# Hybrid block: windowed pooling, gated attention, and routed mixture of experts

A Trainium2 kernel in raw Bass, and a series of changes to it. Each change is traced through the code, then its result is given.

Twelve weight blocks stream from HBM into five `raw` buffers on the sync queue. For each block the scalar engine writes a first part into one of two `w_hi` buffers, the vector engine writes the remainder into `w_lo`, and the tensor engine forms each product from three matmuls on these parts. After the q, k and v projections, a static loop over twenty `UNITS` interleaves pooling, gates, up-projections and six attention steps, with unit results alternating between `bank[6]` and `bank[7]`. An output projection, a router and a run-time loop over pairs of expert items follow. All ordering between queues is by hand-written semaphores: `s_load`, `s_hi` and `s_lo` follow a weight block, `s_unit`, `s_ev` and `s_ga` follow a unit, and `used(b)` names the count after which block `b` is no longer read.

## The inputs

The reference program's inputs, by name, type and shape:

~~~text
x: float32 [1, 256, 1024]
norm1_g: float32 [1, 1024]
w_in: float32 [1, 1024, 4096]
q_norm_g: float32 [1, 64]
k_norm_g: float32 [1, 64]
w_pool_grp: float32 [1, 4, 128, 128]
pool_scale: float32 [1, 512]
w_pool_up: float32 [1, 512, 1024]
w_attn_up: float32 [1, 512, 1024]
w_out: float32 [1, 1024, 1024]
norm2_g: float32 [1, 1024]
w_router: float32 [1, 1024, 32]
b_router: float32 [1, 32]
w_gate_up: float32 [1, 32, 1024, 2048]
b_gate_up: float32 [1, 32, 2048]
w_down: float32 [1, 32, 1024, 1024]
b_down: float32 [1, 32, 1024]
~~~

## The kernel

This version passes the check below. Parts that the changes do not touch are left out, as marked.

~~~python
from contextlib import ExitStack
import concourse.bass as bass
from concourse import mybir
P = 128
ALU = mybir.AluOpType
ACT = mybir.ActivationFunctionType
F32 = mybir.dt.float32
F32R = mybir.dt.float32r
BF16 = mybir.dt.bfloat16
I32 = mybir.dt.int32
U32 = mybir.dt.uint32
AX_X = mybir.AxisListType.X
WINDOWS = (2, 4, 8, 16)
TOP_K = 4
LIMIT = 7.0
ALPHA = 1.702
EPS = 1e-6
FAR = 1000.0
MASKED = -1.0e30
def hybrid_block_kernel(nc, x, norm1_g, w_in, q_norm_g, k_norm_g, w_pool_grp, pool_scale, w_pool_up,
                        w_attn_up, w_out, norm2_g, w_router, b_router, w_gate_up, b_gate_up, w_down,
                        b_down, out):
    D = x.shape[2]
    S = x.shape[1]
    T = S // P
    KD = D // P
    E = w_router.shape[2]
    HD = q_norm_g.shape[1]
    HEADS = w_attn_up.shape[1] // HD
    PAIRS = HEADS // 2
    G = len(WINDOWS)
    BLK = 512
    FH = D // 2
    SLOTS = 64
    MAX_OVER = S * TOP_K // SLOTS
    ITEMS = E + MAX_OVER
    COLS = ITEMS + 2
    NSLOT = 2 * KD
    NDOWN = KD // 2
    PAD = max(WINDOWS)
    EARLY = 5
# ... lines 42 to 45 left out
    with ExitStack() as ctx:
        def sb(name, shape, dt=F32):
            return ctx.enter_context(nc.sbuf_tensor(name, shape, dt))
        def sem(name):
            return ctx.enter_context(nc.semaphore(name))
# ... lines 51 to 71 left out
        def carve(area, lo, *dims, dt=F32):
            n = 1
            for d in dims:
                n *= d
            words = n if dt in (F32, I32, U32) else n // 2
            v = area[:, lo:lo + words]
            if dt != F32:
                v = v.bitcast(dt)
            if len(dims) == 2:
                v = v.rearrange("p (a b) -> p a b", b=dims[1])
            if len(dims) == 3:
                v = v.rearrange("p (a b c) -> p a b c", b=dims[1], c=dims[2])
            return v
        NRAW, NHI, BW = 5, 2, KD * BLK
        HI_AT, PR_AT = 6, 5
        def buffer(name, at, dt):
            return nc.alloc_sbuf_tensor_at(name, [P, BW], dt, offset=ring_at + at * BW * 4)
# ... lines 89 to 107 left out
        UW = PAD + S
# ... lines 109 to 156 left out
        glu = carve(area_x, 0, FH)
        lin = carve(area_x, 512, FH)
        sig = carve(area_x, 1024, FH)
        actT = carve(area_x, 1536, FH // P, P)
        bank = [ctx.enter_context(nc.psum_tensor(f"bank{i}", [P, 512], F32)) for i in range(8)]
        acc, (glu_b, lin_b, y_b, t_b) = bank[0:4], bank[4:8]
        s_x = [sem(f"x_loaded{t}") for t in range(T)]
        s_small, s_rw = sem("small_loaded"), sem("gains_loaded")
        s_bias = sem("biases_loaded")
        BLOCKS = ["q", "k", "v", "u", "gp0", "gp1", "pool_up", "ga0", "ga1", "attn_up", "out0", "out1"]
        s_load = {n: sem(f"{n}_loaded") for n in BLOCKS}
        s_q2 = sem("q_second_half_loaded")
        s_hi, s_lo = sem("first_parts_done"), sem("rests_done")
        s_unit, s_ev, s_ga = sem("unit_done"), sem("unit_evacuated"), sem("attn_gate_ready")
        s_sigp, s_half, s_mf, s_mhi = sem("pool_gate_ready"), sem("mix_hi"), sem("merged_sum"), sem("merged_hi")
        s_const = sem("constants_done")
        s_pool = sem("pool_order")
        s_dve, s_dve2 = sem("dve_order"), sem("dve_loop_order")
        s_act = sem("act_order")
        s_sumsq, s_mean, s_rstd = sem("sumsq_done"), sem("mean_done"), sem("rstd_done")
        s_xn, s_xT, s_hTh, s_hT = sem("xn_ready"), sem("x_transposed"), sem("hT_hi"), sem("hT_ready")
        s_rows, s_cols = sem("rows_transposed"), sem("cols_ready")
        s_proj = sem("projected")
# ... lines 180 to 182 left out
        s_z, s_ln, s_sp = sem("scores_done"), sem("ln_done"), sem("softplus_done")
        s_acc, s_prob, s_o = sem("logprob_done"), sem("prob_done"), sem("attn_done")
        s_oh, s_oT, s_mrg = sem("attnT_hi"), sem("attnT_ready"), sem("merged_ready")
        s_wo, s_x1, s_hn = sem("out_proj_done"), sem("x1_ready"), sem("hn_ready")
        s_hnT, s_hT2, s_hT3 = sem("x1_transposed"), sem("router_in_by_dve"), sem("router_in_by_act")
        s_lgT, s_lgTs, s_lg = sem("logitsT_done"), sem("logitsT_ready"), sem("logits_done")
        s_soft, s_softe = sem("softmax_in"), sem("softmax_exp")
        s_sel, s_cnt = sem("selection_ready"), sem("ranks_done")
        s_p1, s_rest, s_parts = sem("part_cast"), sem("rest_ready"), sem("parts_ready")
        s_tab, s_tabv = sem("table_matmuls"), sem("table_steps")
        s_bready = sem("biases_split")
        s_table, s_ids = sem("pairs_counted"), sem("experts_listed")
        s_sela, s_selb = sem("selector_a_ready"), sem("selector_b_ready")
        s_gl = [sem(f"gate_loaded{i}") for i in range(NSLOT)]
        s_dl = [sem(f"down_loaded{i}") for i in range(NDOWN)]
        s_gu, s_du = sem("gate_slots_used"), sem("down_slots_used")
        s_sr, s_glu, s_sig = sem("swiglu_read"), sem("glu_ready"), sem("sigmoid_ready")
# ... lines 200 to 208 left out
        NROWS = ROW_K + 1
        UNITS = [("u", 0), ("u", 1), ("gp0", 0), ("gp0", 1), ("mix", 0), ("mix", 1), ("gp1", 0), ("gp1", 1)] \
            + [("pool_up", j) for j in range(4)] + [("ga0", 0), ("ga0", 1), ("ga1", 0), ("ga1", 1)] \
            + [("attn_up", j) for j in range(4)]
        STEP = {0: 0, 1: 1, 2: 2, 3: 3, 6: 4, 7: 5}
        def used(b):
            return {0: (s_proj, 2), 1: (s_proj, 4), 2: (s_proj, 6), 3: (s_unit, 2), 4: (s_unit, 4), 5: (s_unit, 8),
                    6: (s_unit, 12), 7: (s_unit, 14), 8: (s_unit, 16), 9: (s_unit, 20), 10: (s_wo, 2),
                    11: (s_wo, 4)}[b]
        HI_OF = {3: 5, 6: 6, 8: 7, 12: 8, 14: 9, 16: 10}
        BOTH, ONE, TWO = slice(0, 2), slice(0, 1), slice(1, 2)
        LO_OF = {3: (5, BOTH), 6: (6, BOTH), 9: (7, ONE), 10: (7, TWO), 12: (8, BOTH), 14: (9, BOTH),
                 16: (10, ONE), 17: (10, TWO)}
        def pieces(b):
            n = 4 if b == 0 else 2
            before = 0 if b == 0 else 4 + 2 * (b - 1)
            return [(i * BW // n, BW // n, before + i + 1) for i in range(n)]
        def unit_wait(eng, n):
            if UNITS[n][0].startswith("ga"):
                eng.wait_ge(s_ga, n - 11)
            else:
                eng.wait_ge(s_ev, n + 1 if n < 12 else n - 3)
        def head_bank(h):
            return 2 * (h // 2 % 3) + h % 2
        SLOT = ((4, 5, 6, 7, 8, 9, 10, 11), (0, 1, 12, 13, 2, 3, 14, 15))
        @block.sync
        def _(sp):
            for t in range(T):
                sp.dma_start(x_sb[:, t], x_t[:, t]).then_inc(s_x[t], 16)
            def load_block(b):
                n = BLOCKS[b]
                if b >= NRAW:
                    sp.wait_ge(*used(b - NRAW))
                if n in col_of:
                    src = w_in_b[col_of[n]]
                elif n.startswith("out"):
                    src = w_out[0].rearrange("(k p) (b n) -> b p k n", p=P, n=BLK)[int(n[3])]
                else:
                    src = {"pool_up": w_pool_up, "attn_up": w_attn_up}[n][0].rearrange("(k p) n -> p k n", p=P)
                dst = raw[b % NRAW][:].rearrange("p (k n) -> p k n", n=src.shape[2])
                if b == 0:
                    for half, loaded in ((slice(0, KD // 2), s_load[n]), (slice(KD // 2, KD), s_q2)):
                        sp.dma_start(dst[:, half, :], src[:, half, :]).then_inc(loaded, 16)
                else:
                    sp.dma_start(dst, src).then_inc(s_load[n], 16)
            for r, src in ((ROW_G1, norm1_g), (ROW_G2, norm2_g), (ROW_PS, pool_scale)):
                n = src.shape[1] // P
                sp.dma_start(rows[r:r + n, :], src[0].rearrange("(k p) -> k p", p=P)).then_inc(s_rw, 16)
            load_block(0)
            sp.dma_start(grp_w, w_pool_grp[0].rearrange("g c d -> c g d")).then_inc(s_small, 16)
            for b in range(1, NRAW):
                load_block(b)
            sp.dma_start(router_w[:], w_router[0].rearrange("(k p) e -> p k e", p=P)).then_inc(s_small, 16)
            sp.dma_start(router_b[:], b_router[0:1, :].to_broadcast([P, E])).then_inc(s_small, 16)
            for b in range(NRAW, len(BLOCKS)):
                if b == 10:
                    sp.wait_ge(s_o, HEADS)
                    sp.dma_start(stage_up, b_gate_up[0]).then_inc(s_bias, 16)
                    sp.dma_start(stage_down, b_down[0]).then_inc(s_bias, 16)
                load_block(b)
            def load_gate(e, half, c):
                s = SLOT[half][c]
                sp.dma_start(gate_ring[:, s, :], w_gate_up[0, e, c * P:(c + 1) * P, :]).then_inc(s_gl[s], 16)
            def load_gate_at(e, half, c):
                s = SLOT[half][c]
                sp.dma_start(gate_ring[:, s, :],
                             w_gate_up[0, bass.ds(e, 1), c * P:(c + 1) * P, :].rearrange("a p n -> (a p) n")) \
                  .then_inc(s_gl[s], 16)
            def load_down(e, c):
                sp.dma_start(down_ring[:, c], w_down[0, e, 2 * c * P:2 * (c + 1) * P, :]
                             .rearrange("(k p) n -> p k n", p=P)).then_inc(s_dl[c], 16)
            def down_src(e, c):
                return w_down[0, bass.ds(e, 1), 2 * c * P:2 * (c + 1) * P, :] \
                    .rearrange("a (k p) n -> p (a k) n", p=P)
            for c in range(KD):
                if c % 2 == 0:
                    sp.wait_ge(*used((7, 8, 9, 9)[c // 2]))
                load_gate(0, 0, c)
            for c in range(KD):
                if c % 4 == 0:
                    sp.wait_ge(*used((10, 11)[c // 4]))
# ... lines 290 to 323 left out
        def _(pool):
            order = [0]
            def link(ins):
                order[0] += 1
                ins.then_inc(s_pool, 1)
                pool.wait_ge(s_pool, order[0])
            consts = [0]
            def const(ins):
                consts[0] += 1
                ins.then_inc(s_const, 1)
                pool.wait_ge(s_const, consts[0])
            def select(view, compare, fill, mult=1, step=-1, base=0, n=P):
                return nc.gpsimd.affine_select(out=view, in_=view, compare_op=compare, fill=fill, base=base,
                                               pattern=[[step, n]], channel_multiplier=mult)
            def power(dst, src, n):
                return nc.gpsimd.tensor_tensor(dst, src, tiny[:, 62:63].to_broadcast([P, n]), ALU.pow)
            link(nc.gpsimd.memset(ident[:], 0.0))
            const(select(ident[:], ALU.not_equal, 1.0))
            link(nc.gpsimd.memset(tiny[:, 62:63], -0.5))
            pool.wait_ge(s_mean, 1)
            power(tiny[:, 4:6], tiny[:, 2:4], T).then_inc(s_rstd, 1)
            pool.wait_ge(s_rstd, 1)
            link(nc.gpsimd.memset(mask_bf, 0.0))
            const(select(mask_bf, ALU.is_gt, MASKED, mult=-1, step=1))
# ... lines 348 to 361 left out
            const(nc.gpsimd.iota(item_table[:], pattern=[[1, COLS + 2]], base=0, channel_multiplier=0))
            pool.wait_ge(s_xT, 1)
            nc.gpsimd.memset(kz, 0.0).then_inc(s_kz0, 1)
            pool.wait_ge(s_kz0, 1)
            for n in range(2):
                pool.wait_ge(s_mean, 2 + n)
                power(tiny[:, 16 + 16 * n:32 + 16 * n], tiny[:, 16 + 16 * n:32 + 16 * n], 2 * HEADS) \
                    .then_inc(s_rstd, 1)
                pool.wait_ge(s_rstd, 2 + n)
            pool.wait_ge(s_mean, 4)
            power(tiny[:, 4:6], tiny[:, 2:4], T).then_inc(s_rstd, 1)
            pool.wait_ge(s_rstd, 4)
            pool.wait_ge(s_wo, 2 * T)
            pool.wait_ge(s_bready, 1)
            const(nc.gpsimd.iota(r_iota, pattern=[[1, E]], base=0, channel_multiplier=0,
                                 allow_small_or_imprecise_dtypes=True))
            const(nc.gpsimd.iota(o_j, pattern=[[1, MAX_OVER]], base=0, channel_multiplier=0,
                                 allow_small_or_imprecise_dtypes=True))
            const(nc.gpsimd.iota(o_e, pattern=[[0, 1]], base=0, channel_multiplier=1,
                                 allow_small_or_imprecise_dtypes=True))
            const(nc.gpsimd.memset(o_neg, -1.0))
            const(nc.gpsimd.memset(place_T, 0.0))
            nc.gpsimd.memset(y_pair, 0.0).then_inc(s_y, 1)
            pool.wait_ge(s_y, 1)
            for t in range(T):
                pool.wait_ge(s_p1, T + t + 1)
                nc.gpsimd.tensor_tensor(parts[:, t, 2 * D:3 * D], rest[:, t], parts[:, t, D:2 * D], ALU.subtract) \
                    .then_inc(s_parts, 1)
                pool.wait_ge(s_parts, t + 1)
        N_CONST = 17
        @block.scalar
        def _(act):
            for r, src in ((ROW_Q, q_norm_g), (ROW_K, k_norm_g)):
                for half in range(2):
                    act.dma_start(rows[r:r + 1, half * HD:(half + 1) * HD], src).then_inc(s_rw, 16)
            for t in range(T):
                act.wait_ge(s_x[t], 16)
                last = nc.scalar.activation(hT.rearrange("p a b -> p (a b)")[:, t * D:(t + 1) * D], x_sb[:, t],
                                            ACT.Square, accum_out=tiny[:, t:t + 1])
            last.then_inc(s_sumsq, 1)
            def split(b, which=slice(0, None)):
                if b >= NHI:
                    act.wait_ge(*used(b - NHI))
                for lo, n, number in pieces(b)[which]:
                    act.wait_ge(s_q2 if b == 0 and number > 2 else s_load[BLOCKS[b]], 16)
                    nc.scalar.activation(w_hi[b % NHI][:, lo:lo + n], raw[b % NRAW][:, lo:lo + n], ACT.Copy) \
                        .then_inc(s_hi, 1)
            split(0, slice(0, 2))
            act.wait_ge(s_cols, 1)
            act.wait_ge(s_xT, 1)
            act.wait_ge(s_mean, 1)
            for k in range(KD):
                if k == KD // 2:
                    split(0, slice(2, 3))
                nc.scalar.activation(act_in[:, 0, k, :], bank[k // 2][:, (k % 2) * S:(k % 2 + 1) * S], ACT.Copy,
                                     scale=cols[:, ROW_G1 + k:ROW_G1 + k + 1]).then_inc(s_hTh, 1)
            split(0, slice(3, 4))
            split(1)
            for n in range(2):
                for t in range(T):
# ... lines 422 to 424 left out
                    nc.scalar.activation(squares[:, t], bank[2 * n + t][:], ACT.Square).then_inc(s_sumsq, 1)
                split(2 + n)
            for t in range(T):
                act.wait_ge(s_proj, 5 + t)
                nc.scalar.activation(vn[:, t], bank[4 + t][:], ACT.Copy).then_inc(s_vn, 1)
            split(4)
            for n, (name, j) in enumerate(UNITS):
                t = STEP.get(n, -1)
                if 0 <= t - 1 < PAIRS:
                    for h in (2 * (t - 1), 2 * (t - 1) + 1):
                        act.wait_ge(s_acc, h + 1)
                        if h >= 2:
                            act.wait_ge(s_o, h - 1)
                        nc.scalar.activation(attn_prob[:, h % 2], bank[head_bank(h)][:, 0:384], ACT.Exp) \
                            .then_inc(s_prob, 1)
                if 0 <= t < PAIRS:
                    for h in (2 * t, 2 * t + 1):
                        act.wait_ge(s_z, h + 1)
                        if h >= 2:
                            act.wait_ge(s_sp, h - 1)
                        nc.scalar.activation(soft[:, h % 2], bank[head_bank(h)][:, 0:384], ACT.Abs).then_inc(s_act, 1)
                        act.wait_ge(s_act, 2 * h + 1)
                        nc.scalar.activation(soft[:, h % 2], soft[:, h % 2], ACT.Exp, scale=-1.0).then_inc(s_act, 1)
                    act.wait_ge(s_act, 4 * t + 4)
                    for h in (2 * t, 2 * t + 1):
                        nc.scalar.activation(soft[:, h % 2], soft[:, h % 2], ACT.Ln, bias=1.0).then_inc(s_ln, 1)
                if 0 <= t - 2 < PAIRS:
                    for h in (2 * (t - 2), 2 * (t - 2) + 1):
                        act.wait_ge(s_o, h + 1)
                        r = slice(h % 2 * HD, (h % 2 + 1) * HD)
                        nc.scalar.activation(mix_in[r, 1, 0, h // 2, :], bank[head_bank(h)][r, 0:S], ACT.Copy) \
                            .then_inc(s_oh, 1)
                if n == 8:
                    act.wait_ge(s_ev, 8)
                    nc.scalar.activation(gate_p.rearrange("p a b -> p (a b)"), gate_p.rearrange("p a b -> p (a b)"),
                                         ACT.Sigmoid).then_inc(s_sigp, 1)
                if n in HI_OF:
                    split(HI_OF[n])
                if name == "mix":
                    act.wait_ge(s_unit, n + 1)
                    for g in (2 * j, 2 * j + 1):
                        nc.scalar.activation(mix_in[:, 0, 0, g, :], bank[6 + n % 2][:, (g % 2) * S:(g % 2 + 1) * S],
                                             ACT.Copy, scale=cols[:, ROW_PS + g:ROW_PS + g + 1]).then_inc(s_half, 1)
                if name.startswith("ga"):
                    act.wait_ge(s_unit, n + 1)
                    k = 4 * int(name[2]) + 2 * j
                    nc.scalar.activation(gate_a[:, k:k + 2, :], bank[6 + n % 2][:].rearrange("p (a n) -> p a n", n=S),
                                         ACT.Sigmoid).then_inc(s_ga, 1)
                if name == "attn_up":
                    act.wait_ge(s_mf, j + 1)
                    nc.scalar.activation(act_in[:, 0, 2 * j:2 * j + 2, :], gate_p[:, 2 * j:2 * j + 2, :], ACT.Copy) \
                        .then_inc(s_mhi, 1)
            split(11)
            for t in range(T):
                act.wait_ge(s_x1, t + 1)
# ... lines 480 to 498 left out
            with act.Fori(0, pairs) as i:
                for half in range(2):
                    act.wait_ge(s_glu, 2 * i + (half + 1))
                    nc.scalar.activation(sig, glu, ACT.Sigmoid, scale=ALPHA).then_inc(s_sig, 1)
                    if half == 0:
                        act.wait_ge(s_ptp, i + 1)
# ... lines 505 to 516 left out
        def _(dve):
            order = [0]
            def link(ins):
                order[0] += 1
                ins.then_inc(s_dve, 1)
                dve.wait_ge(s_dve, order[0])
            def tt(o, a, b, op):
                return nc.vector.tensor_tensor(o, a, b, op)
            def mean(n, view, width):
                nc.vector.tensor_scalar(view[0], view[1], 1.0 / width, EPS, ALU.mult, ALU.add).then_inc(s_mean, 1)
# ... lines 527 to 541 left out
            dve.wait_ge(s_cols, 1)
            def split(b, which=slice(0, None)):
                for lo, n, number in pieces(b)[which]:
                    dve.wait_ge(s_hi, number)
                    tt(w_lo[b % NRAW][:, lo:lo + n], raw[b % NRAW][:, lo:lo + n], w_hi_f[b % NHI][:, lo:lo + n],
                       ALU.subtract).then_inc(s_lo, 1)
            split(0, slice(0, 2))
            for k in range(KD):
# ... lines 550 to 552 left out
                nc.vector.scalar_tensor_tensor(out=act_in[:, 1, k, :], in0=bank[k // 2][:, (k % 2) * S:(k % 2 + 1) * S],
                                               scalar=cols[:, ROW_G1 + k:ROW_G1 + k + 1],
                                               in1=act_f[:, 0, k * S:(k + 1) * S], op0=ALU.mult,
                                               op1=ALU.subtract).then_inc(s_hT, 1)
            split(0, slice(3, 4))
            split(1)
# ... lines 559 to 580 left out
            for b in range(2):
                for half in range(2):
                    r = slice(half * HD, (half + 1) * HD)
                    nc.vector.tensor_scalar(kz_v[r, 2 * b:2 * b + 2, half, :],
                                            bank[b][r, :].rearrange("p (a n) -> p a n", n=S),
                                            cols[r, ROW_K:ROW_K + 1], None, ALU.mult).then_inc(s_qk, 1)
            split(4)
            for v in (uT, sumA, sumB):
                link(nc.vector.memset(v[:, :, 0:PAD], 0.0))
            def first_half(stage, dst):
                link(nc.vector.tensor_copy(dst[0:E, :], stage))
                link(tt(stage, stage, dst[0:E, :], ALU.subtract))
            def second_half(stage, dst):
                mid = mid_part[:, 0:stage.shape[1]]
                link(nc.vector.tensor_copy(mid, stage))
                link(tt(stage, stage, mid, ALU.subtract))
                link(nc.vector.tensor_copy(dst[E:2 * E, :], mid))
                link(nc.vector.tensor_copy(dst[2 * E:3 * E, :], stage))
            for n, (name, j) in enumerate(UNITS):
                t = STEP.get(n, -1)
                if 0 <= t < PAIRS:
                    for h in (2 * t, 2 * t + 1):
                        dve.wait_ge(s_ln, h + 1)
                        if h >= 2:
                            dve.wait_ge(s_acc, h - 1)
                        nc.vector.scalar_tensor_tensor(out=spos[:, h % 2], in0=bank[head_bank(h)][:, 0:384],
                                                       scalar=0.0, in1=soft[:, h % 2], op0=ALU.max,
                                                       op1=ALU.add).then_inc(s_sp, 1)
                if 0 <= t - 2 < PAIRS:
                    for h in (2 * (t - 2), 2 * (t - 2) + 1):
                        dve.wait_ge(s_oh, h + 1)
                        r = slice(h % 2 * HD, (h % 2 + 1) * HD)
                        tt(mix_in[r, 1, 1, h // 2, :], bank[head_bank(h)][r, 0:S],
                           mix_f[r, 2, h // 2 * S:(h // 2 + 1) * S], ALU.subtract).then_inc(s_oT, 1)
                both = bank[6 + n % 2][:].rearrange("p (a n) -> p a n", n=S)
                if name == "u":
                    dve.wait_ge(s_unit, n + 1)
                    nc.vector.tensor_copy(uT[:, 2 * j:2 * j + 2, PAD:], both).then_inc(s_ev, 1)
                    if j == 1:
                        dve.wait_ge(s_ev, n + 1)
                        src = uT
                        for level in range(G):
# ... lines 623 to 627 left out
                        for g, w in enumerate(WINDOWS):
# ... lines 629 to 632 left out
                            link(tt(uT[:, g, PAD:2 * PAD], s[:, 0:PAD], uT[:, g, PAD:2 * PAD], ALU.subtract))
                        nc.vector.memset(tiny[:, 63:64], 0.0).then_inc(s_dT, 1)
                elif name.startswith("gp"):
                    dve.wait_ge(s_unit, n + 1)
                    k = 4 * int(name[2]) + 2 * j
                    nc.vector.tensor_copy(gate_p[:, k:k + 2, :], both).then_inc(s_ev, 1)
                elif name == "mix":
                    for g in (2 * j, 2 * j + 1):
                        dve.wait_ge(s_half, 2 * j + 2)
                        last = nc.vector.scalar_tensor_tensor(
                            out=mix_in[:, 0, 1, g, :], in0=both[:, g % 2], scalar=cols[:, ROW_PS + g:ROW_PS + g + 1],
                            in1=mix_f[:, 0, g * S:(g + 1) * S], op0=ALU.mult, op1=ALU.subtract)
                    last.then_inc(s_ev, 1)
                elif name == "pool_up":
                    dve.wait_ge(s_sigp, 1)
                    dve.wait_ge(s_unit, n + 1)
                    v = gate_p[:, 2 * j:2 * j + 2, :]
                    tt(v, both, v, ALU.mult).then_inc(s_ev, 1)
                elif n == 13:
                    dve.wait_ge(s_bias, 32)
                    first_half(stage_down, bias_down)
                    second_half(stage_down, bias_down)
                elif n == 15:
                    first_half(stage_up, bias_up)
                elif name == "attn_up":
                    dve.wait_ge(s_unit, n + 1)
                    dve.wait_ge(s_ga, 4)
                    v, m = gate_a[:, 2 * j:2 * j + 2, :], gate_p[:, 2 * j:2 * j + 2, :]
                    tt(v, both, v, ALU.mult).then_inc(s_ev, 1)
                    dve.wait_ge(s_ev, n - 3)
                    tt(m, m, v, ALU.add).then_inc(s_mf, 1)
                    if n in LO_OF:
                        split(*LO_OF[n])
                    dve.wait_ge(s_mhi, j + 1)
                    dve.wait_ge(s_mf, j + 1)
                    tt(act_in[:, 1, 2 * j:2 * j + 2, :], m, carve(act_f[:, 0, :], 2 * j * S, 2, S), ALU.subtract) \
                        .then_inc(s_mrg, 1)
                if n in LO_OF and name != "attn_up":
                    split(*LO_OF[n])
            split(11)
            second_half(stage_up, bias_up)
            nc.vector.memset(tiny[:, 63:64], 0.0).then_inc(s_bready, 1)
            for n in range(2):
                for t in range(T):
                    dve.wait_ge(s_wo, 2 * n + t + 1)
                    last = tt(x1[:, t, n * FH:(n + 1) * FH], acc[2 * t + n][:], x_sb[:, t, n * FH:(n + 1) * FH],
                              ALU.add)
                    if n == 1:
                        last.then_inc(s_x1, 1)
            dve.wait_ge(s_sumsq, 7)
            mean(3, (tiny[:, 2:4], tiny[:, 0:2]), D)
            dve.wait_ge(s_hnT, 1)
            for b in (0, 2):
# ... lines 686 to 689 left out
            for t in range(T):
                nc.vector.tensor_scalar(rest[:, t], x1[:, t], tiny[:, 4 + t:5 + t], None, ALU.mult).then_inc(s_hn, 1)
            for t in range(T):
                dve.wait_ge(s_hn, t + 1)
                dve.wait_ge(s_p1, t + 1)
                tt(rest[:, t], rest[:, t], parts[:, t, 0:D], ALU.subtract).then_inc(s_rest, 1)
            dve.wait_ge(s_lgT, 1)
            nc.vector.tensor_copy(lgT, bank[4][0:E, 0:S]).then_inc(s_lgTs, 1)
# ... lines 698 to 707 left out
            link(last)
            tt(r_p, r_top, r_top[:, :, 0:1].to_broadcast([P, T, 8]), ALU.subtract).then_inc(s_soft, 1)
            link(nc.vector.tensor_copy(r_idf, r_idx))
            dve.wait_ge(s_const, N_CONST)
# ... lines 712 to 733 left out
            def places(at):
                iota4 = iota64[:].unsqueeze(1).to_broadcast([P, 2, SLOTS])
                for t in range(T):
                    tt(place_bf[:, t].rearrange("p (j s) -> p j s", s=SLOTS), iota4,
                       pos_item[:, t, at].unsqueeze(2).to_broadcast([P, 2, SLOTS]), ALU.is_equal) \
                        .then_inc(s_onehot, 1)
                return at
            def gated(at):
                for t in range(T):
                    last = tt(place_g[:, t].rearrange("p (j s) -> p j s", s=SLOTS),
                              place_bf[:, t].rearrange("p (j s) -> p j s", s=SLOTS),
                              gate_item[:, t, at].unsqueeze(2).to_broadcast([P, 2, SLOTS]), ALU.mult)
                last.then_inc(s_place, 1)
            def selector(half, col, signal):
                nc.vector.tensor_copy(sel_item[:, half, :], item_sel[:, col].to_broadcast([3 * E, SLOTS])) \
                    .then_inc(signal, 1)
            def evacuate_gather(r):
                src = (t_b, y_b)[r][:].rearrange("p (a n) -> p a n", n=P)
                g = cols[:, ROW_G2 + 4 * r:ROW_G2 + 4 * r + 4].unsqueeze(2).to_broadcast([P, 4, P])
                tt(hT_items[:, 4 * r:4 * r + 4, :], src, g, ALU.mult).then_inc(s_gev, 1)
            places(slice(0, 2))
            dve.wait_ge(s_onehot, T)
# ... lines 756 to 793 left out
            nc.vector.tensor_scalar(item_table[0:1, E:ITEMS], row, -1.0, None, ALU.mult).then_inc(s_ids, 1)
            nc.vector.memset(tiny[:, 63:64], 0.0).then_inc(s_sr, 1)
            dve.wait_ge(s_table, 1)
            pairs = dve.value_load(item_table[0:1, COLS:COLS + 1], min_val=E // 2, max_val=ITEMS // 2)
            with dve.Fori(0, pairs) as i:
                for half in range(2):
                    n1 = 2 * i + (half + 1)
                    dve.wait_ge(s_gu, n1 * KD)
                    nc.vector.tensor_scalar(glu, glu_b[:], LIMIT, None, ALU.min).then_inc(s_glu, 1)
                    nc.vector.tensor_scalar(lin, lin_b[:], LIMIT, -LIMIT, ALU.min, ALU.max).then_inc(s_sr, 1)
                    dve.wait_ge(s_glu, n1)
                    dve.wait_ge(s_sr, n1 + 1)
# ... lines 806 to 811 left out
                    dve.wait_ge(s_sig, n1)
                    tt(lin, lin, sig, ALU.mult).then_inc(s_actr, 1)
                    if half == 1:
                        dve.wait_ge(s_gps, 2 * i + 4)
# ... lines 816 to 831 left out
        def _(pe):
            def mm(o, lhsT, rhs, start):
                return nc.tensor.matmul(o, lhsT, rhs, start=start, stop=True, skip_group_check=True)
            pe.wait_ge(s_const, 1)
            pe.wait_ge(s_rw, 16 * 7)
            nc.tensor.transpose(bank[4][:, 0:NROWS], rows[0:NROWS], ident[0:NROWS, 0:NROWS]).then_inc(s_rows, 1)
            pe.wait_ge(s_xn, T)
# ... lines 839 to 843 left out
            def mm3(o, stat, mov, start):
                mm(o, stat[0], mov[0], start)
                mm(o, stat[0], mov[1], False)
                return mm(o, stat[1], mov[0], False)
            def weights(b, k, width, cols_at, n):
                at = k * width + cols_at
                return w_hi[b % NHI][:, at:at + n], w_lo[b % NRAW][:, at:at + n]
            def acts(k, cols_at=0, n=S):
                return act_in[:, 0, k, cols_at:cols_at + n], act_in[:, 1, k, cols_at:cols_at + n]
            def wait_split(b, k, width):
                for lo, _, number in pieces(b):
                    if lo == k * width:
                        pe.wait_ge(s_lo, number)
            def project(b, name):
                for t in range(T):
                    for k in range(KD):
                        if t == 0:
                            wait_split(b, k, BLK)
                            if b == 0:
                                pe.wait_ge(s_hT, max(k + 1, 2))
                        last = mm3(bank[2 * b + t][:], acts(k, t * P, P), weights(b, k, BLK, 0, BLK), k == 0)
                    last.then_inc(s_proj, 1)
            def transposed(src, b, count):
                pe.wait_ge(s_qkn, count)
                for a in range(PAIRS):
                    for t in range(T):
                        last = nc.tensor.transpose(
                            bank[b + a // 2][:, (a % 2) * S + t * P:(a % 2) * S + (t + 1) * P],
                            src[:, t, a * P:(a + 1) * P], ident[:])
                last.then_inc(s_tr, 1)
            project(0, "q")
# ... lines 875 to 881 left out
            for n, (name, j) in enumerate(UNITS):
                t = STEP.get(n, -1)
                if 0 <= t - 2 < PAIRS:
                    pe.wait_ge(s_prob, 2 * (t - 2) + 2)
                    for key in range(T):
                        for half in range(2):
# ... lines 888 to 891 left out
                            if key == T - 1:
                                last.then_inc(s_o, 1)
                if 0 <= t - 1 < PAIRS:
                    for h in (2 * (t - 1), 2 * (t - 1) + 1):
# ... lines 896 to 911 left out
                for half in range(2):
                    dst = o[:, half * S:(half + 1) * S]
                    if name == "mix":
                        if n == 4 and half == 0:
                            pe.wait_ge(s_dT, 1)
                            pe.wait_ge(s_small, 16 * 3)
                        last = mm(dst, grp_w[:, 2 * j + half, :], uT[:, 2 * j + half, PAD:], half == 0)
                        continue
                    b = BLOCKS.index(name)
                    if name in ("pool_up", "attn_up"):
                        which = name == "attn_up"
                        if j == 0 and half == 0:
                            pe.wait_ge(s_oT, HEADS) if which else unit_wait(pe, 5)
                        for k in range(G):
                            if j == 0 and half == 0:
# ... lines 927 to 975 left out
            def gather(r):
                o = (t_b, y_b)[r]
                for k in range(4 * r, 4 * r + 4):
                    for t in range(T):
                        for part in range(3):
                            last = mm(o[:, (k % 4) * P:(k % 4 + 1) * P],
                                      parts[:, t, part * D + k * P:part * D + (k + 1) * P], place_bf[:, t, :],
                                      k == 4 * r and t == 0 and part == 0)
                last.then_inc(s_gps, 1)
# ... lines 985 to 1002 left out
            def combine():
                for t in range(T):
                    for n in range(2):
                        yield mm(acc[2 * t + n][:], place_T[:, t, :], y_pair[:, n * FH:(n + 1) * FH], False)
# ... lines 1007 to 1070 left out
_INS = ["x", "norm1_g", "w_in", "q_norm_g", "k_norm_g", "w_pool_grp", "pool_scale", "w_pool_up", "w_attn_up",
        "w_out", "norm2_g", "w_router", "b_router", "w_gate_up", "b_gate_up", "w_down", "b_down"]
def kernel(**inputs):
# ... lines 1074 to 1079 left out
    for name in _INS:
        a = _np.ascontiguousarray(inputs[name])
        arrays[f"in_{name}_dram"] = a
        args.append(nc.dram_tensor(f"in_{name}_dram", a.shape, _mybir.dt.from_np(a.dtype),
                                   kind="ExternalInput").ap())
    out = nc.dram_tensor("out_0_dram", inputs["x"].shape, _mybir.dt.float32, kind="ExternalOutput").ap()
# ... lines 1086 to 1089 left out
~~~

## The check

Each version is built for the chip and then run in the instruction-level simulator with its race detector on. The run must end, and the outputs must be finite and agree with the reference within bounds. A version can fail by a data race (a PSUM bank conflict among them), a semaphore race, a deadlock, NaN or inf, wrong values, a read of memory that it has not written, or a refusal by the build. The simulator fills memory that was never written with NaN and refuses most reads of bytes that still belong to an earlier tile.

## Change 1, to the kernel above

~~~diff
--- before.py
+++ after.py
@@ -215,10 +215,7 @@
             return {0: (s_proj, 2), 1: (s_proj, 4), 2: (s_proj, 6), 3: (s_unit, 2), 4: (s_unit, 4), 5: (s_unit, 8),
                     6: (s_unit, 12), 7: (s_unit, 14), 8: (s_unit, 16), 9: (s_unit, 20), 10: (s_wo, 2),
                     11: (s_wo, 4)}[b]
-        HI_OF = {3: 5, 6: 6, 8: 7, 12: 8, 14: 9, 16: 10}
-        BOTH, ONE, TWO = slice(0, 2), slice(0, 1), slice(1, 2)
-        LO_OF = {3: (5, BOTH), 6: (6, BOTH), 9: (7, ONE), 10: (7, TWO), 12: (8, BOTH), 14: (9, BOTH),
-                 16: (10, ONE), 17: (10, TWO)}
+        SPLIT_AT = {2: 5, 4: 6, 8: 7, 12: 8, 14: 9, 16: 10}
         def pieces(b):
             n = 4 if b == 0 else 2
             before = 0 if b == 0 else 4 + 2 * (b - 1)
@@ -429,6 +426,8 @@
                 nc.scalar.activation(vn[:, t], bank[4 + t][:], ACT.Copy).then_inc(s_vn, 1)
             split(4)
             for n, (name, j) in enumerate(UNITS):
+                if n in SPLIT_AT:
+                    split(SPLIT_AT[n])
                 t = STEP.get(n, -1)
                 if 0 <= t - 1 < PAIRS:
                     for h in (2 * (t - 1), 2 * (t - 1) + 1):
@@ -454,17 +453,15 @@
                         r = slice(h % 2 * HD, (h % 2 + 1) * HD)
                         nc.scalar.activation(mix_in[r, 1, 0, h // 2, :], bank[head_bank(h)][r, 0:S], ACT.Copy) \
                             .then_inc(s_oh, 1)
-                if n == 8:
-                    act.wait_ge(s_ev, 8)
-                    nc.scalar.activation(gate_p.rearrange("p a b -> p (a b)"), gate_p.rearrange("p a b -> p (a b)"),
-                                         ACT.Sigmoid).then_inc(s_sigp, 1)
-                if n in HI_OF:
-                    split(HI_OF[n])
                 if name == "mix":
                     act.wait_ge(s_unit, n + 1)
                     for g in (2 * j, 2 * j + 1):
                         nc.scalar.activation(mix_in[:, 0, 0, g, :], bank[6 + n % 2][:, (g % 2) * S:(g % 2 + 1) * S],
                                              ACT.Copy, scale=cols[:, ROW_PS + g:ROW_PS + g + 1]).then_inc(s_half, 1)
+                if n == 8:
+                    act.wait_ge(s_ev, 8)
+                    nc.scalar.activation(gate_p.rearrange("p a b -> p (a b)"), gate_p.rearrange("p a b -> p (a b)"),
+                                         ACT.Sigmoid).then_inc(s_sigp, 1)
                 if name.startswith("ga"):
                     act.wait_ge(s_unit, n + 1)
                     k = 4 * int(name[2]) + 2 * j
@@ -597,6 +594,8 @@
                 link(nc.vector.tensor_copy(dst[E:2 * E, :], mid))
                 link(nc.vector.tensor_copy(dst[2 * E:3 * E, :], stage))
             for n, (name, j) in enumerate(UNITS):
+                if n in SPLIT_AT:
+                    split(SPLIT_AT[n])
                 t = STEP.get(n, -1)
                 if 0 <= t < PAIRS:
                     for h in (2 * t, 2 * t + 1):
@@ -661,14 +660,10 @@
                     tt(v, both, v, ALU.mult).then_inc(s_ev, 1)
                     dve.wait_ge(s_ev, n - 3)
                     tt(m, m, v, ALU.add).then_inc(s_mf, 1)
-                    if n in LO_OF:
-                        split(*LO_OF[n])
                     dve.wait_ge(s_mhi, j + 1)
                     dve.wait_ge(s_mf, j + 1)
                     tt(act_in[:, 1, 2 * j:2 * j + 2, :], m, carve(act_f[:, 0, :], 2 * j * S, 2, S), ALU.subtract) \
                         .then_inc(s_mrg, 1)
-                if n in LO_OF and name != "attn_up":
-                    split(*LO_OF[n])
             split(11)
             second_half(stage_up, bias_up)
             nc.vector.memset(tiny[:, 63:64], 0.0).then_inc(s_bready, 1)
~~~

The change replaces HI_OF and LO_OF with one table, SPLIT_AT, and has the scalar and vector engines run each whole split at the start of the listed unit. Two things are to be checked: whether the s_unit count each moved split waits for is reachable without work queued behind that split, and whether w_hi and w_lo are overwritten only after the last matmul reading the previous block.

The scalar `split(b)` waits on `used(b - NHI)`. For blocks 5 to 10 that is `s_unit` 2, 4, 8, 12, 14 and 16, and `SPLIT_AT` places these splits at the start of units 2, 4, 8, 12, 14 and 16. Each count covers only units that precede the split. The blocks those units read were split earlier: 3 and 4 before the loop, 5 at unit 2 for `gp1`, 6 at unit 4 for `pool_up`, 7 at unit 8, 8 at unit 12. The evacuations and attention steps of those units also stand ahead of the split on both queues. Every count is reachable.

`w_hi[b % NHI]` is rewritten only after `used(b - 2)`, which counts the last matmul of its previous block. For `w_lo[b % NRAW]`, `load_block(b)` waits on `used(b - NRAW)`, the scalar split waits on that load, and the vector split waits on `s_hi`. Both engines split in the order 5 to 11, so the numbers agree: block 5 gives and awaits 13 and 14. Neither buffer is overwritten early.

Verdict: it passes the check.

Result: the version passed the check.

## Change 2, on top of change 1

~~~diff
--- before.py
+++ after.py
@@ -190,7 +190,6 @@
         s_sel, s_cnt = sem("selection_ready"), sem("ranks_done")
         s_p1, s_rest, s_parts = sem("part_cast"), sem("rest_ready"), sem("parts_ready")
         s_tab, s_tabv = sem("table_matmuls"), sem("table_steps")
-        s_bready = sem("biases_split")
         s_table, s_ids = sem("pairs_counted"), sem("experts_listed")
         s_sela, s_selb = sem("selector_a_ready"), sem("selector_b_ready")
         s_gl = [sem(f"gate_loaded{i}") for i in range(NSLOT)]
@@ -258,10 +257,6 @@
             sp.dma_start(router_w[:], w_router[0].rearrange("(k p) e -> p k e", p=P)).then_inc(s_small, 16)
             sp.dma_start(router_b[:], b_router[0:1, :].to_broadcast([P, E])).then_inc(s_small, 16)
             for b in range(NRAW, len(BLOCKS)):
-                if b == 10:
-                    sp.wait_ge(s_o, HEADS)
-                    sp.dma_start(stage_up, b_gate_up[0]).then_inc(s_bias, 16)
-                    sp.dma_start(stage_down, b_down[0]).then_inc(s_bias, 16)
                 load_block(b)
             def load_gate(e, half, c):
                 s = SLOT[half][c]
@@ -277,6 +272,9 @@
             def down_src(e, c):
                 return w_down[0, bass.ds(e, 1), 2 * c * P:2 * (c + 1) * P, :] \
                     .rearrange("a (k p) n -> p (a k) n", p=P)
+            sp.wait_ge(s_o, HEADS)
+            sp.dma_start(stage_up, b_gate_up[0]).then_inc(s_bias, 16)
+            sp.dma_start(stage_down, b_down[0]).then_inc(s_bias, 16)
             for c in range(KD):
                 if c % 2 == 0:
                     sp.wait_ge(*used((7, 8, 9, 9)[c // 2]))
@@ -369,7 +367,6 @@
             power(tiny[:, 4:6], tiny[:, 2:4], T).then_inc(s_rstd, 1)
             pool.wait_ge(s_rstd, 4)
             pool.wait_ge(s_wo, 2 * T)
-            pool.wait_ge(s_bready, 1)
             const(nc.gpsimd.iota(r_iota, pattern=[[1, E]], base=0, channel_multiplier=0,
                                  allow_small_or_imprecise_dtypes=True))
             const(nc.gpsimd.iota(o_j, pattern=[[1, MAX_OVER]], base=0, channel_multiplier=0,
@@ -444,8 +441,7 @@
                         nc.scalar.activation(soft[:, h % 2], bank[head_bank(h)][:, 0:384], ACT.Abs).then_inc(s_act, 1)
                         act.wait_ge(s_act, 2 * h + 1)
                         nc.scalar.activation(soft[:, h % 2], soft[:, h % 2], ACT.Exp, scale=-1.0).then_inc(s_act, 1)
-                    act.wait_ge(s_act, 4 * t + 4)
-                    for h in (2 * t, 2 * t + 1):
+                        act.wait_ge(s_act, 2 * h + 2)
                         nc.scalar.activation(soft[:, h % 2], soft[:, h % 2], ACT.Ln, bias=1.0).then_inc(s_ln, 1)
                 if 0 <= t - 2 < PAIRS:
                     for h in (2 * (t - 2), 2 * (t - 2) + 1):
@@ -584,15 +580,19 @@
             split(4)
             for v in (uT, sumA, sumB):
                 link(nc.vector.memset(v[:, :, 0:PAD], 0.0))
-            def first_half(stage, dst):
-                link(nc.vector.tensor_copy(dst[0:E, :], stage))
-                link(tt(stage, stage, dst[0:E, :], ALU.subtract))
-            def second_half(stage, dst):
-                mid = mid_part[:, 0:stage.shape[1]]
-                link(nc.vector.tensor_copy(mid, stage))
-                link(tt(stage, stage, mid, ALU.subtract))
-                link(nc.vector.tensor_copy(dst[E:2 * E, :], mid))
-                link(nc.vector.tensor_copy(dst[2 * E:3 * E, :], stage))
+            def bias_step(step):
+                for stage, dst in ((stage_up, bias_up), (stage_down, bias_down)):
+                    mid = mid_part[:, 0:stage.shape[1]]
+                    if step == 0:
+                        link(nc.vector.tensor_copy(dst[0:E, :], stage))
+                    elif step == 1:
+                        link(tt(stage, stage, dst[0:E, :], ALU.subtract))
+                    elif step == 2:
+                        link(nc.vector.tensor_copy(mid, stage))
+                        link(tt(stage, stage, mid, ALU.subtract))
+                        link(nc.vector.tensor_copy(dst[E:2 * E, :], mid))
+                    else:
+                        link(nc.vector.tensor_copy(dst[2 * E:3 * E, :], stage))
             for n, (name, j) in enumerate(UNITS):
                 if n in SPLIT_AT:
                     split(SPLIT_AT[n])
@@ -647,12 +647,10 @@
                     dve.wait_ge(s_unit, n + 1)
                     v = gate_p[:, 2 * j:2 * j + 2, :]
                     tt(v, both, v, ALU.mult).then_inc(s_ev, 1)
-                elif n == 13:
-                    dve.wait_ge(s_bias, 32)
-                    first_half(stage_down, bias_down)
-                    second_half(stage_down, bias_down)
-                elif n == 15:
-                    first_half(stage_up, bias_up)
+                elif name.startswith("ga"):
+                    if n == 12:
+                        dve.wait_ge(s_bias, 32)
+                    bias_step(n - 12)
                 elif name == "attn_up":
                     dve.wait_ge(s_unit, n + 1)
                     dve.wait_ge(s_ga, 4)
@@ -665,8 +663,6 @@
                     tt(act_in[:, 1, 2 * j:2 * j + 2, :], m, carve(act_f[:, 0, :], 2 * j * S, 2, S), ALU.subtract) \
                         .then_inc(s_mrg, 1)
             split(11)
-            second_half(stage_up, bias_up)
-            nc.vector.memset(tiny[:, 63:64], 0.0).then_inc(s_bready, 1)
             for n in range(2):
                 for t in range(T):
                     dve.wait_ge(s_wo, 2 * n + t + 1)
~~~

The change loads stage_up and stage_down after all weight blocks, spreads the bias split over units 12 to 15, removes s_bready, and takes each head's Ln directly after its Exp. Two things are to be checked: whether s_bias can reach 32 before anything that depends on vector unit 12, and whether s_wo alone orders the bias steps before the GpSimd writes that s_bready guarded.

The two bias loads stand behind `load_block(11)`, which waits on `used(6)`, that is `s_unit` 12, and behind `s_o` 8. Twelve finished units end with unit 11, whose bank was last filled by unit 9 and evacuated by the vector engine at unit 9. The eighth `s_o` comes from the attention step at unit 7. The vector engine waits for `s_bias` 32 in unit 12, after its split of block 8, so nothing the loads need is queued behind that wait. Two loads of 16 give exactly 32.

`bias_step(n - 12)` runs steps 0 to 3 in units 12 to 15, and every instruction in it goes through `link`, which waits for its completion count. `split(11)` follows the loop on the same queue. `used(11)` is `(s_wo, 4)`, so the fourth `s_wo` follows matmuls on block 11, which need that split. GpSimd waits for `s_wo` 2 * T = 4 before `r_iota`, hence after all bias steps.

For head h, Abs brings `s_act` to 2h + 1 and Exp to 2h + 2, the count awaited before Ln reads the slice.

Verdict: it passes the check.

Result: the version passed the check.

## Change 3, on top of change 2

~~~diff
--- before.py
+++ after.py
@@ -243,8 +243,8 @@
                     src = {"pool_up": w_pool_up, "attn_up": w_attn_up}[n][0].rearrange("(k p) n -> p k n", p=P)
                 dst = raw[b % NRAW][:].rearrange("p (k n) -> p k n", n=src.shape[2])
                 if b == 0:
-                    for half, loaded in ((slice(0, KD // 2), s_load[n]), (slice(KD // 2, KD), s_q2)):
-                        sp.dma_start(dst[:, half, :], src[:, half, :]).then_inc(loaded, 16)
+                    for half in (slice(0, KD // 2), slice(KD // 2, KD)):
+                        sp.dma_start(dst[:, half, :], src[:, half, :]).then_inc(s_load[n], 16)
                 else:
                     sp.dma_start(dst, src).then_inc(s_load[n], 16)
             for r, src in ((ROW_G1, norm1_g), (ROW_G2, norm2_g), (ROW_PS, pool_scale)):
~~~

The change makes both half loads of the first weight block increment s_load["q"], where the second half previously incremented s_q2. Two things are to be checked: whether a count of 16 on s_load["q"] means that the first half has landed in raw[0], and whether every wait on s_q2 that remains in the kernel has an increment to satisfy it.

`load_block(0)` issues its two half loads back to back, with no wait between them, and each adds 16 to `s_load["q"]`, which ends at 32. The scalar `split(0, slice(0, 2))` takes pieces 1 and 2, the first half of `raw[0]`, after waiting for 16 on that semaphore. The Trainium skill's page "DMA: Bandwidth & Descriptors" says that the participating engines of a transfer finish independently and each add one, and that two transfers in flight on one semaphore can fill each other's count. Sixteen can therefore be made up partly of the second half's increments. It does not name the first load, and the Copy into `w_hi[0]` may read bytes of `raw[0]` that have not arrived.

`act.wait_ge(s_q2 if b == 0 and number > 2 else s_load[BLOCKS[b]], 16)` is unchanged, so pieces 3 and 4 still wait on `s_q2`. The removed pair was what incremented it, so it stays at 0 and that wait could never end. It stands later on the scalar queue, at `k == KD // 2`, so the ambiguous wait for piece 1 is met first.

Verdict: it fails with a semaphore race.

Result: the version failed with a semaphore race.

~~~text
SemaphoreRace: Activation (I-693) waits for semaphore $105 q_loaded >= 16, which can be met by SP (I-71) (incremented it to 16) and also by SP (I-72) (incremented it to 32): on hardware the wait may pass after either.
~~~

## Change 4, on top of change 2

~~~diff
--- before.py
+++ after.py
@@ -160,12 +160,10 @@
         actT = carve(area_x, 1536, FH // P, P)
         bank = [ctx.enter_context(nc.psum_tensor(f"bank{i}", [P, 512], F32)) for i in range(8)]
         acc, (glu_b, lin_b, y_b, t_b) = bank[0:4], bank[4:8]
-        s_x = [sem(f"x_loaded{t}") for t in range(T)]
-        s_small, s_rw = sem("small_loaded"), sem("gains_loaded")
+        s_x, s_small, s_rw = sem("x_loaded"), sem("small_loaded"), sem("gains_loaded")
         s_bias = sem("biases_loaded")
         BLOCKS = ["q", "k", "v", "u", "gp0", "gp1", "pool_up", "ga0", "ga1", "attn_up", "out0", "out1"]
         s_load = {n: sem(f"{n}_loaded") for n in BLOCKS}
-        s_q2 = sem("q_second_half_loaded")
         s_hi, s_lo = sem("first_parts_done"), sem("rests_done")
         s_unit, s_ev, s_ga = sem("unit_done"), sem("unit_evacuated"), sem("attn_gate_ready")
         s_sigp, s_half, s_mf, s_mhi = sem("pool_gate_ready"), sem("mix_hi"), sem("merged_sum"), sem("merged_hi")
@@ -190,6 +188,7 @@
         s_sel, s_cnt = sem("selection_ready"), sem("ranks_done")
         s_p1, s_rest, s_parts = sem("part_cast"), sem("rest_ready"), sem("parts_ready")
         s_tab, s_tabv = sem("table_matmuls"), sem("table_steps")
+        s_bready = sem("biases_split")
         s_table, s_ids = sem("pairs_counted"), sem("experts_listed")
         s_sela, s_selb = sem("selector_a_ready"), sem("selector_b_ready")
         s_gl = [sem(f"gate_loaded{i}") for i in range(NSLOT)]
@@ -230,7 +229,7 @@
         @block.sync
         def _(sp):
             for t in range(T):
-                sp.dma_start(x_sb[:, t], x_t[:, t]).then_inc(s_x[t], 16)
+                sp.dma_start(x_sb[:, t], x_t[:, t]).then_inc(s_x, 16)
             def load_block(b):
                 n = BLOCKS[b]
                 if b >= NRAW:
@@ -243,8 +242,8 @@
                     src = {"pool_up": w_pool_up, "attn_up": w_attn_up}[n][0].rearrange("(k p) n -> p k n", p=P)
                 dst = raw[b % NRAW][:].rearrange("p (k n) -> p k n", n=src.shape[2])
                 if b == 0:
-                    for half, loaded in ((slice(0, KD // 2), s_load[n]), (slice(KD // 2, KD), s_q2)):
-                        sp.dma_start(dst[:, half, :], src[:, half, :]).then_inc(loaded, 16)
+                    for half in (slice(0, KD // 2), slice(KD // 2, KD)):
+                        sp.dma_start(dst[:, half, :], src[:, half, :]).then_inc(s_load[n], 16)
                 else:
                     sp.dma_start(dst, src).then_inc(s_load[n], 16)
             for r, src in ((ROW_G1, norm1_g), (ROW_G2, norm2_g), (ROW_PS, pool_scale)):
@@ -389,7 +388,7 @@
                 for half in range(2):
                     act.dma_start(rows[r:r + 1, half * HD:(half + 1) * HD], src).then_inc(s_rw, 16)
             for t in range(T):
-                act.wait_ge(s_x[t], 16)
+                act.wait_ge(s_x, 16 * (t + 1))
                 last = nc.scalar.activation(hT.rearrange("p a b -> p (a b)")[:, t * D:(t + 1) * D], x_sb[:, t],
                                             ACT.Square, accum_out=tiny[:, t:t + 1])
             last.then_inc(s_sumsq, 1)
@@ -397,7 +396,7 @@
                 if b >= NHI:
                     act.wait_ge(*used(b - NHI))
                 for lo, n, number in pieces(b)[which]:
-                    act.wait_ge(s_q2 if b == 0 and number > 2 else s_load[BLOCKS[b]], 16)
+                    act.wait_ge(s_load[BLOCKS[b]], 32 if b == 0 and number > 2 else 16)
                     nc.scalar.activation(w_hi[b % NHI][:, lo:lo + n], raw[b % NRAW][:, lo:lo + n], ACT.Copy) \
                         .then_inc(s_hi, 1)
             split(0, slice(0, 2))
@@ -851,7 +850,7 @@
                         if t == 0:
                             wait_split(b, k, BLK)
                             if b == 0:
-                                pe.wait_ge(s_hT, max(k + 1, 2))
+                                pe.wait_ge(s_hT, k + 1)
                         last = mm3(bank[2 * b + t][:], acts(k, t * P, P), weights(b, k, BLK, 0, BLK), k == 0)
                     last.then_inc(s_proj, 1)
             def transposed(src, b, count):
~~~

The change puts both x loads on one s_x and both "q" half loads on s_load["q"], lowers the first projection's s_hT wait to k + 1, and declares s_bready. Two things are to be checked: whether a count of 16 on each shared semaphore proves its first load landed, and whether bank[0] has been fully read before project(0, "q") writes it.

The sync queue issues the loads of `x_sb[:, 0]` and `x_sb[:, 1]` without a wait between them, and both add 16 to `s_x`. The scalar engine waits for `16 * (t + 1)`: 32 at t = 1, the full total, but 16 at t = 0. With both loads in flight, engines of the second can supply part of those 16, as the Trainium skill's page "DMA: Bandwidth & Descriptors" warns for a shared semaphore. The Square can then read `x_sb[:, 0]` before it has landed. The same holds for `s_load["q"]`: 32 for pieces 3 and 4 is complete, 16 for pieces 1 and 2 is not.

The vector loop reads `bank[k // 2]`, so k = 0 and k = 1 each take 256 columns of `bank[0]`. `project(0, "q")` writes all of `bank[0]` at t = 0, k = 0, now after `s_hT` 1, which proves only the k = 0 read. The columns of k = 1 can be overwritten unread, a second fault.

The Square's wait on `s_x` is the earliest: it heads the scalar engine's compute, ahead of the q split and of the projection. The check stops there.

Verdict: it fails with a semaphore race.

Result: the version failed with a semaphore race.

~~~text
SemaphoreRace: Activation (I-689) waits for semaphore $100 x_loaded >= 16, which can be met by SP (I-66) (incremented it to 16) and also by SP (I-67) (incremented it to 32): on hardware the wait may pass after either.
~~~

## Change 5, on top of change 2

~~~diff
--- before.py
+++ after.py
@@ -241,17 +241,15 @@
                     src = w_out[0].rearrange("(k p) (b n) -> b p k n", p=P, n=BLK)[int(n[3])]
                 else:
                     src = {"pool_up": w_pool_up, "attn_up": w_attn_up}[n][0].rearrange("(k p) n -> p k n", p=P)
-                dst = raw[b % NRAW][:].rearrange("p (k n) -> p k n", n=src.shape[2])
-                if b == 0:
-                    for half, loaded in ((slice(0, KD // 2), s_load[n]), (slice(KD // 2, KD), s_q2)):
-                        sp.dma_start(dst[:, half, :], src[:, half, :]).then_inc(loaded, 16)
-                else:
-                    sp.dma_start(dst, src).then_inc(s_load[n], 16)
+                sp.dma_start(raw[b % NRAW][:].rearrange("p (k n) -> p k n", n=src.shape[2]), src) \
+                  .then_inc(s_load[n], 16)
             for r, src in ((ROW_G1, norm1_g), (ROW_G2, norm2_g), (ROW_PS, pool_scale)):
                 n = src.shape[1] // P
                 sp.dma_start(rows[r:r + n, :], src[0].rearrange("(k p) -> k p", p=P)).then_inc(s_rw, 16)
             load_block(0)
             sp.dma_start(grp_w, w_pool_grp[0].rearrange("g c d -> c g d")).then_inc(s_small, 16)
+            sp.dma_start(stage_up, b_gate_up[0]).then_inc(s_bias, 16)
+            sp.dma_start(stage_down, b_down[0]).then_inc(s_bias, 16)
             for b in range(1, NRAW):
                 load_block(b)
             sp.dma_start(router_w[:], w_router[0].rearrange("(k p) e -> p k e", p=P)).then_inc(s_small, 16)
~~~

The change loads the first weight block with one DMA on s_load["q"] and adds loads of stage_up and stage_down just after grp_w, keeping the later ones. Two things are to be checked: whether every wait on s_q2 still has an increment behind it, and whether stage_up and stage_down hold only finished loads, in bytes nothing else uses, once s_bias reaches 32.

`load_block(0)` now issues one DMA, which adds 16 to `s_load["q"]`, and the code that incremented `s_q2` is gone. The scalar `split` still selects `s_q2` for block 0 when `number > 2`. Pieces 1 and 2 pass, bringing `s_hi` to 2. At `k == KD // 2`, k = 4, `split(0, slice(2, 3))` waits for `s_q2` 16, and the semaphore stays at 0. The scalar queue stops. The vector engine's split of piece 3 needs `s_hi` 3, and the tensor engine's `wait_split(0, 4, BLK)` needs `s_lo` 3. `s_proj` therefore never reaches 2, and the sync queue stays in `load_block(5)`, whose `used(0)` is `(s_proj, 2)`. All of them wait behind one count that nothing produces.

The bias loads carry a second fault. Four transfers now add to `s_bias`, a total of 64, while the vector engine waits for 32, which the early pair alone supplies. The later pair rewrites `stage_up` and `stage_down` with nothing ordering it against `bias_step`. That pair sits behind `load_block(11)`, and `bias_step` in unit 12, so the run stops before either.

Verdict: it deadlocks.

Result: the version deadlocked.

~~~text
DeadlockException: Deadlock detected!
simulate(): machine quiescent with 25 timeline(s) still parked — deadlock:
  core 0 I-1018: parked on SemWait { wait: SyncWait { sync_type: semaphore, id: 118, ant_name: Some("first_parts_done"), wait_mode: sem_ge_imm, wait_value: Some(3), wait_reg: None }, receive_overhead_ns: 7 }
  core 0 I-1020: parked on DeviceAcquire { device: Engine { engine: DVE, component: WAIT_STAGE }, role: OTHER, parts: DeviceParts { mask: 65535, mode: 0 } }
  core 0 I-1022: parked on DeviceAcquire { device: Engine { engine: DVE, component: WAIT_STAGE }, role: OTHER, parts: DeviceParts { mask: 65535, mode: 0 } }
  core 0 I-1024: parked on DeviceAcquire { device: Engine { engine: DVE, component: WAIT_STAGE }, role: OTHER, parts: DeviceParts { mask: 65535, mode: 0 } }
[cut]
~~~
